# A change to a kernel

A Trainium2 kernel in raw Bass. Each change is traced through the code before it is run; then its result is given, and at the end why.

## The inputs

From the reference program:

~~~python
D_MODEL = 2048
BATCH = 1
SEQ = 256
DEPTH = 1
CHUNK = 64
N_MEM = 256
POOL_WINDOWS = (2, 4, 8, 16)
POOL_GROUPS = len(POOL_WINDOWS)
POOL_WIDTH = D_MODEL
POOL_GROUP_DIM = POOL_WIDTH // POOL_GROUPS
SSD_EXPAND = 2
SSD_INNER = SSD_EXPAND * D_MODEL
SSD_HEAD_DIM = 64
SSD_HEADS = SSD_INNER // SSD_HEAD_DIM
SSD_GROUPS = 8
SSD_STATE = 128
SSD_CONV = 4
SSD_CONV_DIM = SSD_INNER + 2 * SSD_GROUPS * SSD_STATE
N_BRANCH = 2
IN_COLS = POOL_WIDTH + SSD_INNER + SSD_CONV_DIM + SSD_HEADS + N_BRANCH * D_MODEL
X_HEADS = 4
X_HEAD_DIM = 128
X_WIDTH = X_HEADS * X_HEAD_DIM
D_FF = 5632
EPS = 1e-6
kernel_name = "hybrid_pool_ssd_macaron_sandwich_block"
~~~

The reference program's inputs, by name, type and shape:

~~~text
x: float32 [1, 256, 2048]
mem: float32 [1, 256, 2048]
ffn1_pre_g: float32 [1, 2048]
ffn1_w1: float32 [1, 2048, 5632]
ffn1_w3: float32 [1, 2048, 5632]
ffn1_w2: float32 [1, 5632, 2048]
ffn1_post_g: float32 [1, 2048]
mix_pre_g: float32 [1, 2048]
w_in: float32 [1, 2048, 16448]
b_gate: float32 [1, 4096]
pool_w: float32 [1, 4, 512, 512]
pool_scale: float32 [1, 2048]
w_pool_out: float32 [1, 2048, 2048]
conv_w: float32 [1, 4, 6144]
conv_b: float32 [1, 6144]
dt_bias: float32 [1, 64]
a_log: float32 [1, 64]
d_skip: float32 [1, 64]
ssd_norm_g: float32 [1, 4096]
w_ssd_out: float32 [1, 4096, 2048]
w_mix_out: float32 [1, 2048, 2048]
mix_post_g: float32 [1, 2048]
xattn_pre_g: float32 [1, 2048]
mem_norm_g: float32 [1, 2048]
w_q: float32 [1, 2048, 512]
w_k: float32 [1, 2048, 512]
w_v: float32 [1, 2048, 512]
w_xo: float32 [1, 512, 2048]
xattn_post_g: float32 [1, 2048]
ffn2_pre_g: float32 [1, 2048]
ffn2_w1: float32 [1, 2048, 5632]
ffn2_w3: float32 [1, 2048, 5632]
ffn2_w2: float32 [1, 5632, 2048]
ffn2_post_g: float32 [1, 2048]
~~~

## The kernel

This version passes the check below. Parts that the changes do not touch are left out, as marked.

~~~python
from contextlib import ExitStack
import concourse.bass as bass
from concourse import mybir
ALU = mybir.AluOpType
ACT = mybir.ActivationFunctionType
F32 = mybir.dt.float32
F32R = mybir.dt.float32r
BF16 = mybir.dt.bfloat16
AX = mybir.AxisListType
P = 128
RING = 4
AHEAD = 3
CK = 2
# ... lines 14 to 21 left out
def hybrid_block(nc, x, mem, ffn1_pre_g, ffn1_w1, ffn1_w3, ffn1_w2, ffn1_post_g, mix_pre_g, w_in, b_gate,
# ... lines 23 to 26 left out
    _, S, D = x.shape
    DFF = ffn1_w1.shape[2]
    INNER = w_ssd_out.shape[1]
    CONV = conv_w.shape[2]
    HEADS = dt_bias.shape[1]
    GROUPS = (CONV - INNER) // 2 // P
    HPG = HEADS // GROUPS
    T = S // P
    KD = D // P
    M = NCOL // P
    NJ = D // NCOL
    NP = DFF // NCOL
    CD = KD // CK
    CF = DFF // P // CK
    CI = INNER // P // CK
    CX = NCOL // P // CK
# ... lines 43 to 87 left out
    def slot(name):
        return jobs[name][0] % 2
# ... lines 90 to 112 left out
    def use(k, name):
        return areas[k].index(name) + 1
    split_kinds = ("pre0", "pre1", "pre2", "pre3", "hidden", "merged", "mem")
    splits = {k: [n for n in areas[k] if isinstance(n, tuple) and n[0] in split_kinds] for k in (0, 1)}
    def high_use(k, name):
        return sum(1 if n[0] in ("hidden", "merged") else 2 for n in splits[k][:splits[k].index(name) + 1])
    def pre_use(k, name):
        return [n for n in splits[k] if n[0][:3] == "pre"].index(name) + 1
    with ExitStack() as ctx:
# ... lines 122 to 124 left out
        wh = at("wh", 16, [P, RING, CK, NCOL], F32R)
        wl = at("wl", 32, [P, RING, CK, NCOL], F32R)
        res = at("res", 48, [P, T, D])
        uh = at("uh", 64, [P, KD, S], F32R)
        ul = at("ul", 80, [P, KD, S], F32R)
        hidh = at("hidh", 96, [P, DFF // P, S], F32R)
        hidl = at("hidl", 140, [P, DFF // P, S], F32R)
# ... lines 132 to 156 left out
        E = at("E", 140, [P, HPG, 2 * P])
# ... lines 158 to 192 left out
        V = at("V", 148, [P, T, NCOL])
# ... lines 194 to 196 left out
        oh = at("oh", 172, [P, M, S], F32R)
        ol = at("ol", 176, [P, M, S], F32R)
        smax = at("smax", 180, [P, 4, T * X_HEADS])
        row_bc = at("row_bc", 200, [P, 2, NCOL])
        d_bc = at("d_bc", 204, [P, HEADS])
        ident = at("ident", 204.5, [P, P])
        tri = at("tri", 205, [P, P])
        cols = at("cols", 205.5, [P, 368])
        stat = at("stat", 206.9375, [P, 32])
        ssq_job = stat[:, 0:8].rearrange("p (t j) -> p t j", t=T)
# ... lines 207 to 213 stand in the diff
            return [(0, q) for q in range(a)] + [(1, 0), (1, 1)] + late + [(1, 2), (1, 3)]
        def updated(n, t, q):
            return updates_before(n) + halves_order(n).index((t, q)) + 1
        def updates_before(n):
            return sum(UPDATES[b] for b in UPDATES if b < n)
        def squares_before(n):
            return n * T
        G_COL = {"pre0": 0, "pre1": KD, "pre2": 2 * KD, "pre3": 3 * KD, "mem": 4 * KD}
        PS_COL, NG_COL, CW_COL, CB_COL = 5 * KD, 6 * KD, 8 * KD, 8 * KD + 192
        J = ctx.enter_context(nc.psum_tensor("J", [P, 2, T, NCOL], F32))
        A = ctx.enter_context(nc.psum_tensor("A", [P, 2, T, NCOL], F32))
        def tok(s):
            return J[:, s]
# ... lines 227 to 231 left out
        def sem(name):
            return ctx.enter_context(nc.semaphore(name))
        loaded = [sem(f"loaded{i}") for i in range(RING)]
        high = sem("high")
        low = sem("low")
        panels = sem("panels")
        used = sem("used")
        evacuated = [sem("evacuated0"), sem("evacuated1")]
        row_loaded = [sem("row_loaded0"), sem("row_loaded1")]
        t_ready = [sem("t_ready0"), sem("t_ready1")]
        t_high = [sem("t_high0"), sem("t_high1")]
        t_moved = [sem("t_moved0"), sem("t_moved1")]
# ... lines 244 to 249 stand in the diff
        rows_loaded = sem("rows_loaded")
        ident_loaded = sem("ident_loaded")
        consts_loaded = sem("consts_loaded")
        cols_ready = sem("cols_ready")
        job_squares = sem("job_squares")
        res_ready = sem("res_ready")
# ... lines 256 to 329 left out
        def act_moves(name):
            return 128 * (SHARED_MOVES.index(name) + 1)
# ... lines 332 to 337 left out
            return x.rearrange("p k (a n) -> p k a n", n=32)
        def by_block(x, t):
            return x.rearrange("p k (a t n) -> p k t a n", t=T, n=32)[:, :, t]
        def hraw_blocks(t):
            return by_block(hraw[:], t)
        def squares_of(name):
# ... lines 344 to 349 stand in the diff
        def panel(w, k, col):
            return w[k * CK * P:(k + 1) * CK * P, col].rearrange("(k p) n -> p k n", p=P)
        C1 = D + INNER
        C3 = C1 + CONV + HEADS
        W_IN = w_in[0]
        block = ctx.enter_context(nc.Block())
        @block.sync
        def _(sp):
            chunk = [0]
            def load(src, i=None, per=0, view=None, top=False):
                c = chunk[0]
                r = c % RING
                if i is not None or c >= RING:
                    sp.wait_ge(low, lin(c - RING + 1, i, per))
# ... lines 364 to 372 left out
            def load_x(k):
                xs = x[0].rearrange("(t p) d -> p t d", p=P)
                if k == 0:
                    c = slice(0, NCOL // 2)
                    sp.dma_start(res[:, :, c], xs[:, :, c]).then_inc(x_first, 16)
                elif k in (1, 2, 4, 5):
                    q = {1: 0, 2: 1, 4: 2, 5: 3}[k]
                    c = slice(q * NCOL + (NCOL // 2 if q == 0 else 0), (q + 1) * NCOL)
                    sp.dma_start(res[:, :, c], xs[:, :, c]).then_inc(x_loaded[q], 16)
# ... lines 382 to 439 left out
            for n in range(UPDATES[4]):
                t = 0 if n < 2 else 1
                c = slice(n * D // 2, (n + 1) * D // 2) if n < 2 else slice((n - 2) * NCOL, (n - 1) * NCOL)
                sp.wait_ge(res_ready, updates_before(4) + n + 1)
                sp.dma_start(out[0, t * P:(t + 1) * P, c], res[:, t, c]).then_inc(stored, 16)
            sp.wait_ge(stored, 16 * UPDATES[4])
        @block.gpsimd
        def _(pool):
# ... lines 448 to 485 left out
            pool.wait_ge(used, end(("down", 0, NJ - 1)))
# ... lines 487 to 494 left out
            pool.wait_ge(t_moved[1], use(1, "csT"))
# ... lines 496 to 511 left out
            for g in range(GROUPS):
# ... lines 513 to 515 left out
                if g < GROUPS - 1:
                    pool.wait_ge(seg_ready, g + 1)
                    pool.wait_ge(conv_done, CONVS.index(("x", 0)) + g + 1)
# ... lines 519 to 529 left out
            pool.wait_ge(used, end(("ssd_out", NJ - 1)))
# ... lines 531 to 545 left out
        def _(pe):
            chunk = [0]
            def take(i=None, per=0):
                c = chunk[0]
                pe.wait_ge(high, lin(c + 1, i, per))
                pe.wait_ge(low, lin(c + 1, i, per))
# ... lines 552 to 557 left out
            def token_chunks(name, xh, xl, ks, last_k, i=None, per=0, before=None):
                o = tok(slot(name))
                for k in ks:
                    if before is not None:
                        before(k)
                    r = take(i, per)
                    for kk in range(CK):
                        for t in range(T):
                            a, b = xh[:, k * CK + kk, t * P:(t + 1) * P], xl[:, k * CK + kk, t * P:(t + 1) * P]
                            nc.tensor.matmul(o[:, t], b, wh[:, r, kk], start=(k == 0 and kk == 0), stop=False)
                            nc.tensor.matmul(o[:, t], a, wh[:, r, kk], start=False, stop=False)
# ... lines 569 to 575 stand in the diff
                    for k, r in held:
                        for kk in range(CK):
                            a, b = xh[:, k * CK + kk, t * P:(t + 1) * P], xl[:, k * CK + kk, t * P:(t + 1) * P]
                            nc.tensor.matmul(o[:, t], b, wh[:, r, kk], start=(k == 0 and kk == 0), stop=False)
                            nc.tensor.matmul(o[:, t], a, wh[:, r, kk], start=False, stop=False)
# ... lines 581 to 586 stand in the diff
                o = feat(slot(name))
                for k in ks:
                    if before is not None:
                        before(k)
                    r = take(i, per)
                    for kk in range(CK):
                        a, b = xh[:, k * CK + kk], xl[:, k * CK + kk]
                        for m in range(M):
                            h, l = wh[:, r, kk, m * P:(m + 1) * P], wl[:, r, kk, m * P:(m + 1) * P]
                            nc.tensor.matmul(o[:, m], h, b, start=(k == 0 and kk == 0 and m % 2 == 0), stop=False,
                                             skip_group_check=True)
                            nc.tensor.matmul(o[:, m], h, a, start=False, stop=False, skip_group_check=True)
                            mm = nc.tensor.matmul(o[:, m], l, a, start=False,
                                                  stop=(k == last_k and kk == CK - 1), skip_group_check=True)
                    mm.then_inc(used, 1)
            def claim_area(k, name, i=None, per=1):
                n = use(k, name) - 1
                if n >= 1:
                    pe.wait_ge(t_moved[k], lin(n, i, per))
            def fill(o, src, n):
                for _ in range(n):
                    nc.tensor.matmul(o, src[:], src[:], start=True, stop=True)
            def pass_chunk(name, n, k, order, feature=False, after_first=lambda: None):
                c = chunk[0]
                r = c % RING
                chunk[0] += 1
                q = k // 2
                a, area_name = q % 2, (f"pre{n}", q)
                pe.wait_ge(high, c + 1)
                pe.wait_ge(t_high[a], high_use(a, area_name) - 1 + k % 2)
                for p, which in enumerate(order):
                    if which == "low_x" and k % 2 == 0:
                        pe.wait_ge(half_low[a], pre_use(a, area_name))
                    elif which == "low_x":
                        pe.wait_ge(t_moved[a], use(a, area_name))
                    elif which == "low_w":
                        pe.wait_ge(low, c + 1)
                    xs = ul if which == "low_x" else uh
                    ws = wl if which == "low_w" else wh
                    for kk in range(CK):
                        begin = k == 0 and kk == 0 and p == 0
                        if feature:
                            for m in range(M):
                                mm = nc.tensor.matmul(feat(slot(name))[:, m], ws[:, r, kk, m * P:(m + 1) * P], xs[:, k * CK + kk],
                                                      start=(begin and m % 2 == 0), stop=False, skip_group_check=True)
                        else:
                            for t in range(T):
                                mm = nc.tensor.matmul(tok(slot(name))[:, t], xs[:, k * CK + kk, t * P:(t + 1) * P], ws[:, r, kk],
                                                      start=begin, stop=False)
                    if p == 0:
                        after_first()
                mm.then_inc(used, 1)
            W_FIRST = ("high", "low_w", "low_x")
            X_FIRST = ("high", "low_x", "low_w")
            def turn(k, src):
                o = area(k)
                for m in range(M):
                    for t in range(T):
                        tr = nc.tensor.transpose(o[:, m, t * P:(t + 1) * P], src[:, t, m * P:(m + 1) * P], ident[:])
                tr.then_inc(t_ready[k], 1)
            def turn_res(n, qs):
                for q in qs:
                    if n == 0:
                        pe.wait_ge(x_loaded[q], 16)
                    else:
                        pe.wait_ge(res_ready, updates_before(n) + T * (q + 1))
                    claim_area(q % 2, (f"pre{n}", q))
                    turn(q % 2, res[:, :, q * NCOL:(q + 1) * NCOL])
            def turn_half(n, t, q):
                pe.wait_ge(res_ready, updated(n, t, q))
                if t == 0:
                    claim_area(q % 2, (f"pre{n}", q))
                for m in range(M):
                    c = slice(q * NCOL + m * P, q * NCOL + (m + 1) * P)
# ... lines 661 to 666 stand in the diff
                    for t in range(T):
# ... lines 668 to 681 stand in the diff
                pass_chunk(name, n, 2, X_FIRST, feature)
                pass_chunk(name, n, 3, X_FIRST, feature)
            def pre_wait(n):
                def before(k):
                    if k % 2 == 0:
                        q = k // 2
                        pe.wait_ge(t_moved[q % 2], use(q % 2, (f"pre{n}", q)))
                return before
            def turn_rows():
                pe.wait_ge(rows_loaded, 16 * 9)
                widths = (P, 96, 96, 48)
                for n, wd in enumerate(widths):
                    tr = nc.tensor.transpose(J[:, 1, 0, sum(widths[:n]):sum(widths[:n + 1])], rows[0:wd, n, :], ident[0:wd, 0:wd])
                tr.then_inc(cols_ready, 1)
            def ffn(f):
# ... lines 697 to 700 left out
                def pair(i=None):
# ... lines 702 to 704 left out
                    before = pre_wait(n) if i is None else None
# ... lines 706 to 722 left out
                pair()
                with pe.Fori(1, NP) as j:
                    pair(j)
                pe.wait_ge(hid_low, turned_before(f + 1))
                chunk[0] = first(("down", f, 0))
                for j in range(NJ):
                    name = ("down", f, j)
                    claim(name)
                    token_chunks(name, hidh, hidl, range(2), CF - 1)
                    if j == 0:
                        turn_hidden()
                    token_chunks(name, hidh, hidl, range(2, CF - 3), CF - 1)
                    pe.wait_ge(t_moved[0], use(0, ("hidden", f, NP - 1)))
# ... lines 736 to 742 stand in the diff
            pe.wait_ge(ident_loaded, 16)
            pe.wait_ge(first_row_loaded, 16)
            nc.tensor.transpose(J[:, 0, 0, 0:KD], rows[0:KD, 0, :], ident[0:KD, 0:KD]).then_inc(cols_ready, 1)
            fill(J[:, 1, 1, 0:P], ident, 2)
            turn_x_half(0)
            fill(J[:, 1, 1, 0:P], ident, 5)
            turn_x_half(1)
            fill(J[:, 1, 1, 0:P], ident, 1)
# ... lines 751 to 754 left out
            token_chunks("pin0", uh, ul, range(4, 7), CD - 1, before=pre_wait(1))
            pe.wait_ge(normed, 2)
            claim_area(0, "rbc")
            nc.tensor.matmul(A[:, 0, 0, 0:S], ones[:], diag[:].rearrange("p t n -> p (t n)"), start=True, stop=True).then_inc(t_ready[0], 1)
            token_chunks("pin0", uh, ul, range(7, CD), CD - 1, before=pre_wait(1))
# ... lines 760 to 764 left out
            for k in range(KD):
                nc.tensor.matmul(o, wdh[:, k], ul[:, k], start=(k == 0), stop=False)
                nc.tensor.matmul(o, wdh[:, k], uh[:, k], start=False, stop=False)
                mm = nc.tensor.matmul(o, wdl[:, k], uh[:, k], start=False, stop=(k == KD - 1))
            mm.then_inc(used, 1)
# ... lines 770 to 779 left out
            for t in range(T):
                tr = nc.tensor.transpose(A[:, 1, 0, t * HEADS:(t + 1) * HEADS], dt_rows[:, t * P:(t + 1) * P], ident[0:HEADS, 0:HEADS])
            tr.then_inc(t_ready[1], 1)
# ... lines 783 to 788 left out
            nc.tensor.matmul(A[:, 1, 1, 0:HEADS], upper[:], small[:, AV], start=True, stop=True).then_inc(t_ready[1], 1)
            token_chunks("pin1", uh, ul, range(7, CD), CD - 1)
            claim_area(1, "csT")
            nc.tensor.transpose(A[:, 1, 0, 0:P], small[:, CS:CS + T].rearrange("p t h -> p (t h)"), ident[:]).then_inc(t_ready[1], 1)
# ... lines 793 to 806 left out
            def cb(half, pair):
                pe.wait_ge(bc_silu, 2 * half + 2)
                claim_area(1, ("cb", 2 * half + pair))
                for q in range(2):
                    m = 2 * pair + q
                    nc.tensor.matmul(A[:, 1, q, 0:S], bT[:, m, 0:P], cT[:, m, :], start=True, stop=True)
                    mm = nc.tensor.matmul(A[:, 1, q, S:S + P], bT[:, m, P:S], cT[:, m, P:S], start=True, stop=True)
                mm.then_inc(t_ready[1], 1)
# ... lines 815 to 821 left out
            def ssd(i=None):
                pe.wait_ge(w_ready, lin(GROUPS, i, 1) if i is None else i)
                pe.wait_ge(xdt_ready, lin(GROUPS, i, 1) if i is None else i)
                pe.wait_ge(t_moved[0], use(0, ("mid", GROUPS - 1)) - 1 if i is None else lin(use(0, ("mid", 0)) - 3, i, 2))
                nc.tensor.matmul(A[:, 0, 0], mid[:], Xrem[:], start=True, stop=True).then_inc(t_ready[0], 1)
                pe.wait_ge(t_moved[1], use(1, ("Y", GROUPS - 1)) - 1 if i is None else lin(use(1, ("Y", 0)) - 2, i, 1))
                for h in range(HPG):
                    c = slice(h * HEAD_DIM, (h + 1) * HEAD_DIM)
                    nc.tensor.matmul(A[:, 1, 0, c], E[:, h, 0:P], Xdt[:, 0, c], start=True, stop=True)
                    mm = nc.tensor.matmul(A[:, 1, 1, c], E[:, h, P:2 * P], Xdt[:, 1, c], start=True, stop=True)
                mm.then_inc(t_ready[1], 1)
            def turn_x(i=None):
                pe.wait_ge(xc_silu, GROUPS if i is None else i)
                n = use(0, ("xT", 0)) - 1
                pe.wait_ge(t_moved[0], n + 2 * (GROUPS - 1) if i is None else lin(n - 2, i, 2))
                for t in range(T):
                    for m in range(M):
                        tr = nc.tensor.transpose(A[:, 0, t, m * P:(m + 1) * P], xc[:, m, t * P:(t + 1) * P], ident[:])
                tr.then_inc(t_ready[0], 1)
# ... lines 841 to 880 left out
            for j in range(NJ):
# ... lines 882 to 884 left out
                for k in range(CD):
                    if j == 0 and k == 3:
                        turn_merged(NJ - 1)
                    if j == 0 and k == CD - 2:
                        pe.wait_ge(t_moved[0], use(0, ("merged", NJ - 1)))
# ... lines 890 to 896 left out
            feature_chunks("q", uh, ul, range(0, 2), CD - 1, before=pre_wait(2))
            turn_res(2, (2, 3))
            feature_chunks("q", uh, ul, range(2, CD), CD - 1, before=pre_wait(2))
# ... lines 900 to 903 left out
            for t in range(T):
                claim_area(t, f"score{t}")
                for h in range(X_HEADS):
                    mm = nc.tensor.matmul(area(t)[:, h], qT[:, h, t * P:(t + 1) * P], kT[:, h], start=True, stop=True)
                mm.then_inc(t_ready[t], 1)
            token_chunks("v", memh, meml, range(1, 7), CD - 1)
            pe.wait_ge(probs_scaled, T)
            for mt in range(T):
                claim_area(mt, f"probT{mt}")
                for h in range(X_HEADS):
                    for t in range(T):
                        tr = nc.tensor.transpose(area(mt)[:, h, t * P:(t + 1) * P], prob[:, t, h, mt * P:(mt + 1) * P], ident[:])
                tr.then_inc(t_ready[mt], 1)
            last_by_half("v", memh, meml, CD)
            claim("attend")
            for mt in range(T):
                pe.wait_ge(t_moved[mt], use(mt, f"probT{mt}"))
            for mt in range(T):
                pe.wait_ge(v_moved, mt + 1)
                for h in range(X_HEADS):
                    mm = nc.tensor.matmul(feat(slot("attend"))[:, h], V[:, mt, h * P:(h + 1) * P], probT[:, mt, h],
                                          start=(mt == 0 and h % 2 == 0), stop=(mt == T - 1), skip_group_check=True)
                    if mt == T - 1 and h % 2 == 1:
                        mm.then_inc(attended, 1)
            pe.wait_ge(o_low, 1)
# ... lines 929 to 935 stand in the diff
                    pe.wait_ge(evacuated[slot("attend")], moved("attend"))
                token_chunks(("xo", j), oh, ol, range(1, CX), CX - 1)
            ffn(1)
            assert chunk[0] == NCH
        @block.scalar
        def _(act):
            at_chunk = [0]
            act.dma_start(ident[:], identity).then_inc(ident_loaded, 16)
            act.dma_start(rows[0:KD, 0, :], ffn1_pre_g[0].rearrange("(b p) -> b p", p=P)).then_inc(first_row_loaded, 16)
            def advance(i=None, per=0):
                c = at_chunk[0] + AHEAD
                at_chunk[0] += 1
                if c < NCH:
                    r = c % RING
                    act.wait_ge(loaded[r], lin(16 * (c // RING + 1), i, 16 * per // RING))
                    if i is not None or c >= RING:
                        act.wait_ge(used, lin(c - RING + 1, i, per))
                    nc.scalar.activation(wh[:, r], raw[:, r], ACT.Copy).then_inc(high, 1)
# ... lines 954 to 957 left out
            def done(i=None, per=0):
                act.wait_ge(used, lin(at_chunk[0], i, per))
            def first_split(r):
                act.wait_ge(loaded[r], 16)
                nc.scalar.activation(wh[:, r], raw[:, r], ACT.Copy).then_inc(high, 1)
            roots = [0]
            def root(n, i=None, ap=slice(0, T)):
                act.wait_ge(var_ready, lin(n, i, 1))
                nc.scalar.activation(ss[:, ap], sv[:, ap], ACT.Sqrt).then_inc(root_ready, 1)
            def fetch_root(n):
                nc.scalar.activation(stat[:, 28 + n:29 + n], ident[:, 0:1], ACT.Sqrt)
            def next_root(ap=slice(0, T)):
                roots[0] += 1
                root(roots[0], None, ap)
            def job_square(name, n, col):
                if n >= 1:
                    act.wait_ge(job_squares, n)
                for t in range(T):
# ... lines 976 to 982 stand in the diff
                to(end(name) - 2)
                act.wait_ge(evacuated[slot(before)], moved(before))
                for t in range(T):
# ... lines 986 to 993 stand in the diff
                    act.wait_ge(var_ready, roots[0])
# ... lines 995 to 1000 stand in the diff
                area_high(k, gain, dst, range(M))
            def area_high(k, gain, dst, ms):
                for m in ms:
                    a = nc.scalar.activation(dst[:, m], area(k)[:, m], ACT.Copy, scale=cols[:, gain + m:gain + m + 1])
                    if m % 2 == 1:
                        a.then_inc(t_high[k], 1)
            def pre_high(n, q):
                split_area(q % 2, (f"pre{n}", q), G_COL[f"pre{n}"] + q * M, uh[:, q * M:(q + 1) * M])
            def res_square(n, t):
# ... lines 1010 to 1013 left out
                else:
                    act.wait_ge(res_ready, updates_before(n + 1))
                nc.scalar.activation(F[:, t], res[:, t], ACT.Square, accum_out=ssq_res[:, t:t + 1]).then_inc(res_squares, 1)
            def pre_norm_behind(n, first_splits=lambda r: None):
                if n == 0:
                    act.wait_ge(x_half_turned, 1)
                    area_high(0, G_COL["pre0"], uh, range(0, 2))
                    first_splits(0)
                    act.wait_ge(t_ready[0], 1)
                    area_high(0, G_COL["pre0"], uh, range(2, M))
                    first_splits(1)
# ... lines 1025 to 1031 stand in the diff
                pre_high(n, 2)
                advance()
                if n == 0:
                    advance()
                pre_high(n, 3)
                advance()
# ... lines 1038 to 1042 left out
            def ffn(f):
# ... lines 1044 to 1057 left out
                def last_high():
                    act.wait_ge(t_ready[0], use(0, ("hidden", f, NP - 1)))
                    nc.scalar.activation(hidh[:, (NP - 1) * M:NP * M], area(0), ACT.Copy).then_inc(t_high[0], 1)
                c0 = first(("gate", f, 0))
                def pair(i=None):
# ... lines 1063 to 1070 left out
                pair()
                with act.Fori(1, NP) as j:
                    pair(j)
                d0 = first(("down", f, 0))
# ... lines 1075 to 1077 left out
                fetch_root(1 + f)
                for j in range(NJ - 1):
                    to(end(("down", f, j)))
                    done()
                    if j >= 1:
                        job_square(("down", f, j), squares_of(("down", f, j)), slice(j, j + 1))
# ... lines 1084 to 1090 stand in the diff
            pre_norm_behind(0, first_split)
            ffn(0)
            pre_norm_behind(1)
            def tokens_out(name, dst, i=None, per=0):
                n = f_number(name)
                act.wait_ge(used, lin(end(name), i, per))
                if n >= 1 or i is not None:
                    act.wait_ge(f_turned, lin(n, i, 1))
                for t in range(T):
                    a = nc.scalar.activation(dst[:, t], tok(slot(name))[:, t], ACT.Copy, scale=sr_u[:, t:t + 1])
# ... lines 1101 to 1115 left out
            act.wait_ge(t_moved[1], use(1, "dt"))
            nc.scalar.activation(dtw[:, EX:EX + T], dtw[:, DTR:DTR + T], ACT.Abs).then_inc(dt_func, 1)
            act.wait_ge(dt_func, 2)
            nc.scalar.activation(dtw[:, EX:EX + T], dtw[:, EX:EX + T], ACT.Exp, scale=-1.0).then_inc(dt_func, 1)
# ... lines 1120 to 1122 left out
            def pool_high(g):
                act.wait_ge(pooled_ready, g + 1)
                if g >= 1:
                    act.wait_ge(used, end(f"pw{g - 1}"))
                nc.scalar.activation(poolh[:], win_a[:], ACT.Copy).then_inc(pooled_high, 1)
# ... lines 1128 to 1187 left out
            def finish_z(g0, i=None):
                act.wait_ge(used, lin(end(("z", g0)), i, 2 * CD))
# ... lines 1190 to 1196 left out
            def x_copy(g0, i=None):
                act.wait_ge(t_ready[0], lin(use(0, ("xT", g0)), i, 2))
                nc.scalar.activation(X[:], A[:, 0], ACT.Copy).then_inc(t_moved[0], 1)
# ... lines 1200 to 1262 left out
            for j in range(NJ):
# ... lines 1264 to 1270 left out
                else:
                    to(nxt + 3)
                    act.wait_ge(t_ready[0], use(0, ("merged", j)))
                    nc.scalar.activation(uh[:, j * M:(j + 1) * M], area(0), ACT.Copy).then_inc(t_high[0], 1)
            to(first(("mix_out", 0)) + 4)
            act.wait_ge(mem_loaded, 16)
            for t in range(T):
                if t >= 1:
                    act.wait_ge(mem_squares, t)
                nc.scalar.activation(mem_junk[:], memx[:, t], ACT.Square, accum_out=ssq_res[:, t:t + 1]).then_inc(mem_squares, 1)
# ... lines 1281 to 1299 left out
            nc.scalar.activation(k_raw[:], tok(slot("k")), ACT.Copy).then_inc(evacuated[slot("k")], 1)
# ... lines 1301 to 1309 left out
            nc.scalar.activation(qT[:], feat(slot("q")), ACT.Copy).then_inc(evacuated[slot("q")], 1)
# ... lines 1311 to 1320 left out
            for mt in range(T):
                act.wait_ge(t_ready[mt], use(mt, f"probT{mt}"))
                nc.scalar.activation(probT[:, mt], area(mt), ACT.Copy).then_inc(t_moved[mt], 1)
            to(end("v"))
            act.wait_ge(half_done, half("v"))
            nc.scalar.activation(V[:, 0], tok(slot("v"))[:, 0], ACT.Copy).then_inc(v_moved, 1)
            done()
            nc.scalar.activation(V[:, 1], tok(slot("v"))[:, 1], ACT.Copy).then_inc(v_moved, 1)
            act.wait_ge(v_moved, T)
            act.sem_inc(evacuated[slot("v")], 1)
            for b in range(2):
                act.wait_ge(attended, b + 1)
                nc.scalar.activation(oh[:, 2 * b:2 * b + 2], feat(slot("attend"))[:, 2 * b:2 * b + 2], ACT.Copy).then_inc(o_high, 1)
            for j in range(NJ):
                if j == 0:
# ... lines 1336 to 1342 stand in the diff
                job_square(("xo", j), squares_of(("xo", j)), col=slice(j, j + 1))
            pre_norm_behind(3)
            ffn(1)
        @block.vector
        def _(dve):
            at_chunk = [0]
# ... lines 1349 to 1354 left out
            def advance(i=None, per=0):
                c = at_chunk[0] + AHEAD
                at_chunk[0] += 1
                if c < NCH:
                    r = c % RING
                    dve.wait_ge(high, lin(c + 1, i, per))
                    nc.vector.tensor_tensor(wl[:, r], raw[:, r], wh[:, r].bitcast(F32), ALU.subtract).then_inc(low, 1)
# ... lines 1362 to 1365 left out
            def done(i=None, per=0):
                dve.wait_ge(used, lin(at_chunk[0], i, per))
            def first_split(r):
                dve.wait_ge(high, r + 1)
                nc.vector.tensor_tensor(wl[:, r], raw[:, r], wh[:, r].bitcast(F32), ALU.subtract).then_inc(low, 1)
            roots = [0]
            def inv_root(total, n_elem, ap=slice(0, T)):
                roots[0] += 1
                nc.vector.tensor_scalar(sv[:, ap], total, 1.0 / n_elem, EPS, ALU.mult, ALU.add).then_inc(var_ready, 1)
# ... lines 1375 to 1383 left out
            def gain_product(name, i, col):
                row_wait(name, i)
                nc.vector.tensor_tensor(F[:, :, col], tok(slot(name)),
                                        row_bc[:, slot(name)].unsqueeze(1).to_broadcast([P, T, NCOL]),
                                        ALU.mult).then_inc(evacuated[slot(name)], 1)
            def post_var(factor):
                link(nc.vector.tensor_reduce(ssum, ssq_job, AX.X, ALU.add))
                f = factor ** -2
                nc.vector.tensor_scalar(sv, ssum, f / D, f * EPS, ALU.mult, ALU.add).then_inc(var_ready, 1)
            def update(n, t, c):
                nc.vector.scalar_tensor_tensor(out=res[:, t, c], in0=F[:, t, c], scalar=sr[:, t:t + 1], in1=res[:, t, c],
                                               op0=ALU.mult, op1=ALU.add).then_inc(res_ready, 1)
            def post_norm(n, last_name, pause=lambda: None):
# ... lines 1397 to 1401 left out
                for q in range(NJ):
                    for t in range(T):
                        update(n, t, slice(q * NCOL, (q + 1) * NCOL))
                    if q == 1:
                        pause()
            def partial(factor):
                f = factor ** -2
                link(nc.vector.tensor_reduce(ssum, ssq_job[:, :, 0:NJ - 1], AX.X, ALU.add))
# ... lines 1410 to 1415 stand in the diff
                col = slice((NJ - 1) * NCOL, D)
                def quarter(t, q):
                    update(n, t, slice(q * NCOL, (q + 1) * NCOL))
                def gain(t):
                    if t == 0:
                        row_wait(name)
                    g = nc.vector.tensor_tensor(F[:, t, col], tok(slot(name))[:, t], row_bc[:, slot(name)], ALU.mult)
# ... lines 1423 to 1431 left out
                for t in range(T):
                    dve.wait_ge(half_squares, T * HALF_NORMS.index(n) + t + 1)
                    if n not in T0_FIRST:
                        gain(t)
                        inverse(t)
                        if t == 0:
                            for q in range(2):
                                update(n, t, slice(q * D // 2, (q + 1) * D // 2))
                        else:
                            for q in range(NJ):
                                quarter(t, q)
                    elif t == 0:
                        inverse(t)
                        for q in range(NJ - 1):
                            quarter(0, q)
# ... lines 1447 to 1457 stand in the diff
                        quarter(1, 2)
                        gain(t)
                        lows(1)
                        advance()
                        quarter(1, 3)
                to(end(name))
            def low_area(k, name, gain, hi, dst, ms):
                for m in ms:
                    if m % 2 == 0:
                        dve.wait_ge(t_high[k], high_use(k, name) - 1 + m // 2)
                    l = nc.vector.scalar_tensor_tensor(out=dst[:, m], in0=area(k)[:, m], scalar=cols[:, gain + m:gain + m + 1],
                                                       in1=hi[:, m].bitcast(F32), op0=ALU.mult, op1=ALU.subtract)
                    if m == 1:
                        l.then_inc(half_low[k], 1)
                    elif m == M - 1:
                        l.then_inc(t_moved[k], 1)
            def pre_low(n, q, ms=range(M)):
                low_area(q % 2, (f"pre{n}", q), G_COL[f"pre{n}"] + q * M, uh[:, q * M:(q + 1) * M], ul[:, q * M:(q + 1) * M], ms)
            def pre_root(n):
                dve.wait_ge(res_squares, squares_before(n) + T)
                roots[0] += 1
                nc.vector.tensor_scalar(sv, ssq_res, 1.0 / D, EPS, ALU.mult, ALU.add).then_inc(var_ready, 1)
                dve.wait_ge(root_ready, roots[0])
            def pre_norm_behind(n, first_splits=lambda r: None):
# ... lines 1482 to 1494 left out
                if n == 0:
                    dve.wait_ge(cols_ready, 3)
                    nc.vector.tensor_copy(cols[:, KD:], J[:, 1, 0, KD:368]).then_inc(cols_ready, 1)
# ... lines 1498 to 1508 left out
            def turn_blocks(dst, src, done):
                for t in range(T):
                    tr = nc.vector.transpose(dst.rearrange("p c k t n -> p t k c n")[:, t], src[:, t].rearrange("p (k c n) -> p k c n", k=M, n=32))
                tr.then_inc(done, 1)
            def ffn(f):
# ... lines 1514 to 1524 left out
                def last_low():
                    dve.wait_ge(t_high[0], high_use(0, ("hidden", f, NP - 1)))
                    sl = slice((NP - 1) * M, NP * M)
                    nc.vector.tensor_tensor(hidl[:, sl], area(0), hidh[:, sl].bitcast(F32), ALU.subtract).then_inc(t_moved[0], 1)
                def pair(i=None):
# ... lines 1530 to 1556 left out
            nc.vector.tensor_copy(cols[:, 0:KD], J[:, 0, 0, 0:KD]).then_inc(cols_ready, 1)
# ... lines 1558 to 1562 left out
            def pool_window(g):
# ... lines 1564 to 1578 left out
                nc.vector.tensor_tensor(win_a[:], win_b[:], pool_x[:], ALU.subtract).then_inc(pooled_ready, 1)
            def pool_low(g):
                dve.wait_ge(pooled_high, g + 1)
                nc.vector.tensor_tensor(pooll[:], win_a[:], poolh[:].bitcast(F32), ALU.subtract).then_inc(pooled_low, 1)
# ... lines 1583 to 1620 left out
            dve.wait_ge(t_ready[0], use(0, "rbc"))
            nc.vector.tensor_copy(rbc[:], A[:, 0, 0, 0:S]).then_inc(t_moved[0], 1)
            to(end("pin0"))
            turn_tokens("pin0", f_raw)
            dve.wait_ge(t_moved[0], use(0, "rbc"))
# ... lines 1626 to 1628 left out
            nc.vector.tensor_tensor(dt_rows[:], J[0:HEADS, slot("dt"), 0, 0:S], rbc[0:HEADS], ALU.mult).then_inc(evacuated[slot("dt")], 1)
            to(end("dt") + 2)
            dve.wait_ge(mix_loaded, 64)
            dve.wait_ge(t_ready[1], use(1, "dt"))
            dtr, ab, ex, lg = (dtw[:, n:n + T] for n in (DTR, AB, EX, LG))
            dtv, av = (small[:, n:n + T] for n in (DTV, AV))
            nc.vector.tensor_tensor(dtr, A[:, 1, 0, 0:T * HEADS].rearrange("p (t h) -> p t h", t=T),
                                    dtb_bc[:].unsqueeze(1).to_broadcast([P, T, HEADS]), ALU.add).then_inc(t_moved[1], 1)
# ... lines 1637 to 1649 left out
            nc.vector.scalar_tensor_tensor(out=av, in0=dtv, scalar=-1.0, in1=small[:, EA].unsqueeze(1).to_broadcast([P, T, HEADS]),
                                           op0=ALU.mult, op1=ALU.mult).then_inc(a_ready, 1)
# ... lines 1652 to 1656 left out
            dve.wait_ge(t_ready[1], use(1, "cs"))
            link(nc.vector.tensor_copy(small[:, REM], A[:, 1, 1, 0:HEADS]))
            nc.vector.tensor_copy(small[:, CS:CS + T], A[:, 1, 0, 0:T * HEADS].rearrange("p (t h) -> p t h", t=T)).then_inc(t_moved[1], 1)
            for g in range(3):
                to(end(f"pin{g + 1}"))
                turn_tokens(f"pin{g + 1}", f_raw)
                if g == 0:
                    dve.wait_ge(t_ready[1], use(1, "csT"))
                    nc.vector.tensor_copy(cst[:], A[:, 1, 0, 0:P]).then_inc(t_moved[1], 1)
# ... lines 1666 to 1674 left out
            with dve.Fori(0, NJ) as j:
# ... lines 1676 to 1690 left out
                nc.vector.tensor_tensor(F[:, :, bass.ds(j * NCOL, NCOL)], tok(slot(("pool_out", 0))), sig_a[:],
                                        ALU.mult).then_inc(merged, 1)
# ... lines 1693 to 1703 left out
            def cb_masked(half, pair):
                dve.wait_ge(t_ready[1], use(1, ("cb", 2 * half + pair)))
# ... lines 1706 to 1710 left out
                l.then_inc(t_moved[1], 1)
# ... lines 1712 to 1715 left out
            dve.wait_ge(t_moved[1], use(1, ("cb", 1)))
# ... lines 1717 to 1723 left out
            def finish_gate(g0, i=None):
                dve.wait_ge(t_ready[1], lin(use(1, ("Y", g0)), i, 1))
# ... lines 1726 to 1764 left out
            def group(i=None):
# ... lines 1766 to 1770 left out
                def subtract(hs):
# ... lines 1772 to 1984 left out
~~~

## The check

Each version is built for the chip and then run in the instruction-level simulator with its race detector on. The run must end, and the outputs must be finite and agree with the reference within bounds. A version can fail by a data race, a semaphore race, a deadlock, NaN or inf, wrong values, a read of memory that it has not written, or a refusal by the build. The simulator fills memory that was never written with NaN and refuses most reads of bytes that still belong to an earlier tile.

## Change 1, to the kernel above

~~~diff
--- before.py
+++ after.py
@@ -207,7 +207,7 @@
         ssum, sv, ss, sr, ssq_res, sr_u, sr_q, part = (stat[:, 8 + 2 * i:10 + 2 * i] for i in range(8))
         HALF_NORMS = (1, 3, 4)
         UPDATES = {1: NJ * T, 2: NJ * T, 3: NJ * T, 4: 2 + NJ}
-        T0_FIRST = {1: NJ, 3: NJ - 1}
+        T0_FIRST = {1: NJ - 1, 3: NJ - 1}
         def halves_order(n):
             a = T0_FIRST[n]
             late = [(0, q) for q in range(a, NJ)]
@@ -244,6 +244,9 @@
         x_loaded = [sem(f"x_loaded{q}") for q in range(4)]
         x_first = sem("x_first")
         x_half_turned = sem("x_half_turned")
+        lead_turned = sem("lead_turned")
+        lead_high = sem("lead_high")
+        lead_low = sem("lead_low")
         fill_ready = sem("fill_ready")
         half_low = [sem("half_low0"), sem("half_low1")]
         first_row_loaded = sem("first_row_loaded")
@@ -344,6 +347,9 @@
             stage = ("down", 0) if name[:2] == ("down", 0) else ("down", 1) if name[:2] == ("down", 1) else name[0]
             before = {("down", 0): 0, "mix_out": NJ - 1, "xo": 2 * NJ - 1, ("down", 1): 3 * NJ - 2}[stage]
             return before + name[-1]
+        LEADS = (1, 3)
+        def lead_pair(n, pair):
+            return 2 * LEADS.index(n) + pair + 1
         HALVES = {("down", 0, NJ - 1): 3, "v": 1, ("xo", NJ - 1): CX, ("down", 1, NJ - 1): 3}
         def half(name):
             return list(HALVES).index(name) + 1
@@ -569,7 +575,7 @@
                             mm = nc.tensor.matmul(o[:, t], a, wl[:, r, kk], start=False,
                                                   stop=(k == last_k and kk == CK - 1))
                     mm.then_inc(used, 1)
-            def last_by_half(name, xh, xl, n):
+            def last_by_half(name, xh, xl, n, lead=None):
                 o = tok(slot(name))
                 held = [(k, take()) for k in range(n - HALVES[name], n)]
                 for t in range(T):
@@ -581,6 +587,8 @@
                             mm = nc.tensor.matmul(o[:, t], a, wl[:, r, kk], start=False, stop=(k == n - 1 and kk == CK - 1))
                         if t == T - 1:
                             mm.then_inc(used, 1)
+                        if t == T - 1 and lead is not None and k == n - HALVES[name] + 1:
+                            turn_lead(lead, 0)
                     if t == 0:
                         mm.then_inc(half_done, 1)
             def feature_chunks(name, xh, xl, ks, last_k, i=None, per=0, before=None):
@@ -661,6 +669,35 @@
                     tr = nc.tensor.transpose(area(q % 2)[:, m, t * P:(t + 1) * P], res[:, t, c], ident[:])
                 if t == T - 1:
                     tr.then_inc(t_ready[q % 2], 1)
+            def turn_lead(n, t):
+                pe.wait_ge(res_ready, updated(n, t, 0))
+                if t == 0:
+                    claim_area(0, (f"pre{n}", 0))
+                for m in range(M):
+                    tr = nc.tensor.transpose(A[:, 0, t, m * P:(m + 1) * P], res[:, t, m * P:(m + 1) * P], ident[:])
+                tr.then_inc(lead_turned if t == 0 else t_ready[0], 1)
+            def half_pass(name, n, k, t, which, begin=False):
+                c = chunk[0] + k
+                r = c % RING
+                area_name = (f"pre{n}", 0)
+                if which == "low_w":
+                    pe.wait_ge(low, c + 1)
+                else:
+                    pe.wait_ge(high, c + 1)
+                if t == 0:
+                    pe.wait_ge(lead_low if which == "low_x" else lead_high, lead_pair(n, k))
+                elif which != "low_x":
+                    pe.wait_ge(t_high[0], high_use(0, area_name) - 1 + k)
+                elif k == 0:
+                    pe.wait_ge(half_low[0], pre_use(0, area_name))
+                else:
+                    pe.wait_ge(t_moved[0], use(0, area_name))
+                xs = ul if which == "low_x" else uh
+                ws = wl if which == "low_w" else wh
+                for kk in range(CK):
+                    mm = nc.tensor.matmul(tok(slot(name))[:, t], xs[:, k * CK + kk, t * P:(t + 1) * P], ws[:, r, kk],
+                                          start=begin and kk == 0, stop=False)
+                return mm
             def turn_x_half(h):
                 pe.wait_ge(x_loaded[0] if h else x_first, 16)
                 for m in range(2 * h, 2 * h + 2):
@@ -668,14 +705,22 @@
                         tr = nc.tensor.transpose(area(0)[:, m, t * P:(t + 1) * P], res[:, t, m * P:(m + 1) * P], ident[:])
                 tr.then_inc(t_ready[0] if h else x_half_turned, 1)
             def after_halves(name, n, feature=False):
-                idle = J[:, slot(name), 1, 0:P]
-                turn_half(n, 0, 0)
                 turn_half(n, 0, 1)
-                fill(idle, ident, 8)
-                turn_half(n, 1, 0)
-                fill(idle, ident, 5)
-                pass_chunk(name, n, 0, W_FIRST, feature, after_first=lambda: turn_half(n, 1, 1))
-                pass_chunk(name, n, 1, X_FIRST, feature)
+                half_pass(name, n, 0, 0, "high", begin=True)
+                half_pass(name, n, 0, 0, "low_w")
+                turn_lead(n, 1)
+                half_pass(name, n, 0, 0, "low_x")
+                half_pass(name, n, 1, 0, "high")
+                half_pass(name, n, 0, 1, "high", begin=True)
+                half_pass(name, n, 0, 1, "low_w")
+                turn_half(n, 1, 1)
+                half_pass(name, n, 1, 0, "low_x")
+                half_pass(name, n, 0, 1, "low_x").then_inc(used, 1)
+                half_pass(name, n, 1, 1, "high")
+                half_pass(name, n, 1, 1, "low_x")
+                half_pass(name, n, 1, 0, "low_w")
+                half_pass(name, n, 1, 1, "low_w").then_inc(used, 1)
+                chunk[0] += 2
                 for q in (2, 3):
                     for t in range(T):
                         turn_half(n, t, q)
@@ -736,7 +781,7 @@
                     if j < NJ - 1:
                         token_chunks(name, hidh, hidl, range(CF - 3, CF), CF - 1)
                     else:
-                        last_by_half(name, hidh, hidl, CF)
+                        last_by_half(name, hidh, hidl, CF, lead=1 if f == 0 else None)
                 chunk[0] = end(("down", f, NJ - 1))
             pe.wait_ge(fill_ready, 1)
             fill(J[:, 1, 1, 0:P], ones, 9)
@@ -929,7 +974,7 @@
             for j in range(NJ):
                 claim(("xo", j))
                 if j == NJ - 1:
-                    last_by_half(("xo", j), oh, ol, CX)
+                    last_by_half(("xo", j), oh, ol, CX, lead=3)
                     break
                 token_chunks(("xo", j), oh, ol, range(0, 1), CX - 1)
                 if j == 0:
@@ -976,7 +1021,13 @@
                     sq = nc.scalar.activation(A[:, 1, t], tok(slot(name))[:, t], ACT.Square, accum_out=ssq_job[:, t, col])
                 sq.then_inc(job_squares, 1)
             halved = [0]
-            def last_squares(name, factor):
+            def lead_high_copy(n, t, ms):
+                for m in ms:
+                    c = G_COL[f"pre{n}"] + m
+                    a = nc.scalar.activation(uh[:, m, t * P:(t + 1) * P], A[:, 0, t, m * P:(m + 1) * P], ACT.Copy, scale=cols[:, c:c + 1])
+                    if m % 2 == 1:
+                        a.then_inc(lead_high if t == 0 else t_high[0], 1)
+            def last_squares(name, factor, lead=None):
                 j = NJ - 1
                 f = factor ** -2
                 before = names[number(name) - 1]
@@ -986,8 +1037,11 @@
                     if t == 0:
                         act.wait_ge(half_done, half(name))
                     else:
+                        if lead == 1:
+                            act.wait_ge(lead_turned, LEADS.index(lead) + 1)
+                            lead_high_copy(lead, 0, range(0, 2))
                         act.wait_ge(used, end(name))
-                    nc.scalar.activation(tok(slot(before))[:, 0], tok(slot(name))[:, t], ACT.Square,
+                    nc.scalar.activation(tok(slot(before))[:, 1], tok(slot(name))[:, t], ACT.Square,
                                          accum_out=ssq_job[:, t, j:j + 1]).then_inc(half_squares, 1)
                     halved[0] += 1
                     roots[0] += 1
@@ -995,6 +1049,9 @@
                     act.wait_ge(half_squares, halved[0])
                     nc.scalar.activation(ss[:, t:t + 1], ssq_job[:, t, j:j + 1], ACT.Sqrt, bias=part[:, t:t + 1],
                                          scale=f / D).then_inc(root_ready, 1)
+                if lead is not None:
+                    act.wait_ge(lead_turned, LEADS.index(lead) + 1)
+                    lead_high_copy(lead, 0, range(2 if lead == 1 else 0, M))
                 to(end(name) - 1)
             def split_area(k, name, gain, dst):
                 act.wait_ge(t_ready[k], use(k, name))
@@ -1025,7 +1082,8 @@
                     pre_high(n, 1)
                     first_splits(2)
                 else:
-                    pre_high(n, 0)
+                    act.wait_ge(t_ready[0], use(0, (f"pre{n}", 0)))
+                    lead_high_copy(n, 1, range(M))
                     advance()
                     pre_high(n, 1)
                 advance()
@@ -1084,7 +1142,7 @@
                     else:
                         act.wait_ge(evacuated[slot(("up", f, 0))], moved(("up", f, NP - 1)))
                         job_square(("down", f, j), squares_of(("down", f, j)), slice(j, j + 1))
-                last_squares(("down", f, NJ - 1), 0.5)
+                last_squares(("down", f, NJ - 1), 0.5, lead=1 if f == 0 else None)
             act.wait_ge(ident_loaded, 16)
             fetch_root(0)
             act.wait_ge(cols_ready, 2)
@@ -1336,7 +1394,7 @@
                     to(end(("xo", 0)) - 1)
                     fetch_root(3)
                 if j == NJ - 1:
-                    last_squares(("xo", j), 1.0)
+                    last_squares(("xo", j), 1.0, lead=3)
                     break
                 to(end(("xo", j)))
                 done()
@@ -1410,6 +1468,22 @@
                 for t in range(T):
                     ap = slice(t, t + 1)
                     nc.vector.tensor_scalar(part[:, ap], ssum[:, ap], f / D, f * EPS, ALU.mult, ALU.add).then_inc(var_ready, 1)
+            def lead_low_copy(n, t, ms):
+                for m in ms:
+                    if t == 0 and m % 2 == 0:
+                        dve.wait_ge(lead_high, lead_pair(n, m // 2))
+                    elif t == T - 1 and m == 0:
+                        dve.wait_ge(t_high[0], high_use(0, (f"pre{n}", 0)))
+                    c = G_COL[f"pre{n}"] + m
+                    ts = slice(t * P, (t + 1) * P)
+                    l = nc.vector.scalar_tensor_tensor(out=ul[:, m, ts], in0=A[:, 0, t, m * P:(m + 1) * P], scalar=cols[:, c:c + 1],
+                                                       in1=uh[:, m, ts].bitcast(F32), op0=ALU.mult, op1=ALU.subtract)
+                    if t == 0 and m % 2 == 1:
+                        l.then_inc(lead_low, 1)
+                    elif m == 1:
+                        l.then_inc(half_low[0], 1)
+                    elif m == M - 1:
+                        l.then_inc(t_moved[0], 1)
             def post_halves(n, name, factor, lows=lambda q: None):
                 partial(factor)
                 to(end(name) - 2)
@@ -1447,11 +1521,15 @@
                         gain(t)
                         for q in range(NJ - 1, T0_FIRST[n]):
                             quarter(0, q)
+                        if n == 1:
+                            dve.wait_ge(lead_turned, LEADS.index(n) + 1)
+                            lead_low_copy(n, 0, range(0, 2))
                     else:
                         inverse(t)
                         quarter(1, 0)
                         quarter(1, 1)
-                        lows(0)
+                        lead_low_copy(n, 0, range(2 if n == 1 else 0, M))
+                        lead_low_copy(n, 1, range(M))
                         advance()
                         for q in range(T0_FIRST[n], NJ):
                             quarter(0, q)
~~~

### Trace

1. Hunks in order.
- `T0_FIRST[1]` goes from 4 to 3, which changes `halves_order(1)` and `updated`.
- Semaphores `lead_turned`, `lead_high` and `lead_low` are added, with helper `lead_pair`.
- `last_by_half` may call `turn_lead(lead, 0)` inside its t=1 pass.
- `turn_lead` and `half_pass` are new on PE. They touch `A[:, 0, t]`, `uh`, `ul` and `J[:, slot, t]`.
- `after_halves` loses its fills and two `pass_chunk` calls, and gains twelve half passes.
- ACT: `lead_high_copy` is new. The Square junk moves from `J[:, before, 0]` to `J[:, before, 1]`, and `pre_high(n, 0)` is replaced.
- DVE: `lead_low_copy` replaces `lows(0)`, with an early part for n=1.
- The callers pass lead=1 for the first down stage and lead=3 for xo.

2. Update order. With a=3 the list is (0,0),(0,1),(0,2),(1,0),(1,1),(0,3),(1,2),(1,3). For n=1, DVE issues quarters 0 to 2 at t=0. `range(NJ - 1, T0_FIRST[n])` is `range(3, 3)`, so nothing more is issued there. It then issues (1,0), (1,1), (0,3) from `range(3, 4)`, then (1,2) and (1,3). The eight updates agree with the list, and `gain(0)` still precedes (0,3).

3. Semaphore counts. `lead_high` rises at m=1 and m=3 of t=0, two per lead, so `lead_pair` gives 1, 2 for n=1 and 3, 4 for n=3. `lead_low` has the same counts. `lead_turned` rises once per lead. The t=1 copies add two to `t_high[0]`, as `area_high` did. They also add one to `half_low[0]` at m=1 and one to `t_moved[0]` at m=3. `t_ready[0]` rises once, from `turn_lead(n, 1)`. In `lead_low_copy` the first branch catches t=0, m=1, so `half_low` is not raised early. The counts close.

4. Can `turn_lead(1, 0)` block PE before the job ends? For n=1 it follows chunk CF-2 of t=1, and waits for update (0,0). That update needs `inverse(0)`, the t=0 Square and `half_done`, which PE raised after the t=0 pass. DVE's `to(end(name) - 2)` splits up to chunk index end, which needs used >= end-3. The three held chunks begin at end-3, so that count is already met. For xo, CX=2 and the call follows the last used increment. No cycle arises.

5. PE against DVE and ACT in `after_halves`, with first chunk c=end.
- `half_pass(0, 0, "high")` needs `lead_high` pair 0, which ACT raises without PE progress beyond `turn_lead(n, 0)`.
- "low_w" needs low >= end+1, already produced by `to(end-2)`.
- `turn_lead(n, 1)` needs (1,0), which DVE issues before its lead copies.
- t=0 "low_x" needs `lead_low` pair 0. For n=3 that follows (1,1) and still needs only ACT.
- High of chunk end+1 comes from ACT's `to(end(name) - 1)`, needing used >= end-2.
- The t=1 passes need ACT's copies, which wait for `t_ready[0]`, already signalled.
- The last low_w needs low >= end+2. DVE's `advance()` after the lead copies handles index end+1. It follows t=1 highs, which PE has enabled.

No wait points backwards.

6. Ring release. Chunk 0 has high, low_w and low_x at t=0, and the same at t=1, with `used` raised on the last. Chunk 1's six passes end on its own increment. Weights are not overwritten early. The offsets `chunk[0] + k`, then `chunk[0] += 2`, leave chunk 2 next.

7. Accumulation. Each `J[:, slot, t]` is one 2 KiB bank. `start=begin and kk == 0` fires once per bank, on chunk 0 high. No second group shares the bank, so every later pass adds. `half_pass` ignores `feature`. The n=3 consumer is the FFN gate, whose caller is left out. The feature call printed is "q" under n=2, which does not take this path.

8. Junk target. Does the Square into `J[:, before, 1]` meet PE's next job in that slot? The early t=0 passes write bank `[:, 0]`. The t=1 passes follow `turn_lead(n, 1)`, which waits for update (1,0). That needs `inverse(1)`, the root and the t=1 Square. ACT waits for `evacuated[slot(before)]` before the first junk write. This closes, and explains why the bank index moved. The claim before `after_halves` is in left-out lines.

9. `uh` and `ul`. The lead writes cover k 0..3, one token half each. Down jobs read `hidh`/`hidl` and xo reads `oh`/`ol`, so no open PE read uses these bytes. DVE reads `uh[:, m, ts]` only after `lead_high` or the full `t_high[0]`. PE reads each half after the matching count. Engines and memories are legal: transposes go to PSUM, and DVE has one PSUM input.

10. Layout of A. `area(0)` in the old form put m=0,1 in bank 0 and m=2,3 in bank 1. The new form puts t=0 wholly in bank `A[:, 0, 0]` and t=1 in `A[:, 0, 1]`. Writers and both readers use the new form. `turn_lead(n, 1)` writes the bank of t=1 while t=0 is read, so PE stays clear. `claim_area(0, ...)` covers the previous tenant, and pre q=2 claims after `t_moved[0]`.

11. Do ACT and DVE read one bank together? For t=1 DVE waits for `high_use(...)`, both pairs, so ACT has finished. For t=0 it waits only for pair 0 before m=0,1, while ACT's m=2,3 copy of the same bank has no wait on DVE. The Trainium skill's PSUM page says that two engines reading one bank and quadrant at once collide. So the order is by time only.

For n=1, DVE's two short copies start at once on `lead_high`. ACT first waits for PE's last t=1 chunk, then runs a 512-wide Square and a root before m=2. For n=3, DVE runs `inverse(1)` and two 512-wide updates after the root, while ACT runs four 128-wide copies from the same point. The ScalarE page gives about 0.3 µs each and the VectorE page more than 0.5 µs per fp32 two-input update. The windows probably stay apart, yet no semaphore enforces it. No data is written by either read, so it is not a byte race.

12. Weighing. Counts, update order, ring release, accumulation flags and the junk bank all close. The open point is step 11: a read against a read in `A[:, 0, 0]`, which fails only if the check demands a semaphore order between bank readers or the copies overlap. The riskiest new write, PE's t=1 half passes over the junk bank, is closed by `pe.wait_ge(res_ready, updated(n, t, 0))`. The forecast is a pass, with a bank conflict as the main alternative.

Verdict before the run: it passes the check (chance of passing: 62 in 100).

### Result

The version failed with a data race.

~~~text
PsumBankConflict: PSUM bank conflict (core 0): Activation READ(A) and the earlier DVE READ(A) both use PSUM bank 4, partitions 0-31, and nothing orders them: the earlier instruction is DVE instruction #362 and engine Activation is only synchronized with DVE instructions through #357.
Prior Instruction I-13874 : DVE TensorScalarPtr out=[dt.float32r@ul_54_set+256:[[4096, 128], [1, 128]]] in=[dt.float32@A_set+128:[[2048, 128], [1, 128]], dt.float32@cols_127_set+17:[[368, 128], [1, 1]], dt.float32@uh_53_set+256:[[4096, 128], [1, 128]]] op0=AluOpType.mult reverse0=False op1=AluOpType.subtract reverse1=False apply_transpose=False is_tensor_scalar_addr=False is_scalar_tensor_tensor=True is_tensor_tensor_scan=False negate_second_output=False  update:S[lead_low]++1
Current Instruction I-11551 : ACT Activation wait:S[lead_turned]>=1 out=[dt.float32r@uh_53_set+512:[[4096, 128], [1, 128]]] in=[dt.float32@A_set+256:[[2048, 128], [1, 128]], 0, dt.float32@cols_127_set+18:[[368, 128], [1, 1]], 0] func=ActivationFunctionType.Copy 
~~~

## Trying a fix

Step 11 found this: DVE #362, the `ul` write for t=0, m=1, and the ACT copy of m=2 both read PSUM bank 4, with ACT synchronized only through #357. Lead 1 needs an ACT wait on `lead_low`; lead 3 needs DVE to await both `lead_high` pairs.

~~~diff
--- before.py
+++ after.py
@@ -1052,4 +1052,6 @@
                 if lead is not None:
                     act.wait_ge(lead_turned, LEADS.index(lead) + 1)
+                    if lead == 1:
+                        act.wait_ge(lead_low, lead_pair(lead, 0))
                     lead_high_copy(lead, 0, range(2 if lead == 1 else 0, M))
                 to(end(name) - 1)
@@ -1472,5 +1474,5 @@
                 for m in ms:
                     if t == 0 and m % 2 == 0:
-                        dve.wait_ge(lead_high, lead_pair(n, m // 2))
+                        dve.wait_ge(lead_high, lead_pair(n, ms[-1] // 2))
                     elif t == T - 1 and m == 0:
                         dve.wait_ge(t_high[0], high_use(0, (f"pre{n}", 0)))
~~~

For lead 1 the bank's readers now alternate: ACT m=0,1, DVE m=0,1, ACT m=2,3, DVE m=2,3. For lead 3 ACT finishes all four copies first. DVE raises the awaited `lead_low` before it waits for the second half square, so no cycle forms, and no count changes. The remaining risk is a later conflict that the first one hid, in the new half passes or in memory whose earlier users are left out. A pass is more likely. Chance of passing: 77 in 100.

The patched version passed the check.

The run confirms that the two waits together pass the check; the patched version was not run on a chip. They cure the fault, and give up only overlap between DVE and ACT reads in `A[:, 0, 0]`. No run tested the lead 3 hunk alone, so its need rests on the code. Lead 3 could instead take the ACT wait on `lead_low`, put between its m=1 and m=2 copies, which would hold ACT behind DVE's first two t=1 updates.

## Why change 1 failed

The rule is that two engines reading one PSUM bank and quadrant need an order too. The message states it, and the Trainium skill's PSUM page adds that read with read raises `PSUM_COLLISION`, mostly with wrong data. Before the change, m=0,1 and m=2,3 lay in different banks, so `low_area` could run beside `area_high`. A chip is harmed whenever the reads overlap; how often they would was not run.

The trace in hindsight. Step 11 found the exact pair and the missing wait, then dropped it: "The windows probably stay apart, yet no semaphore enforces it." Step 12 turned that into a pass. Elapsed time was taken as an order, although the check runs with a race detector, which asks what orders the accesses, and step 12 itself named a bank conflict as the main alternative. "No data is written by either read" does not help either, since colliding reads can return wrong data.

The timing was also loose. For n=1 DVE's two copies need not "start at once on `lead_high`": `turn_lead(1, 0)` waits only for update (0,0), while updates (0,1) and (0,2) and `gain(0)` still stand before the copies in DVE's order, so they may start later and nearer to ACT's m=2. By the ScalarE page a 128-wide copy with a pointer scale costs about 0.39 µs, not 0.3. Four, less overlap, take about 1.26 µs, against about 1.38 µs for two DVE updates at the VectorE page's fp32 two-input rate, plus `inverse(1)`: a thin margin for n=3.

Step 10 noted the layout change without drawing its consequence for readers that had been kept apart by bank. Step 11 covers n=3 as well, where the patched version adds an order of its own.

Step 5 also says that DVE issues (1,0) before its lead copies. For n=1 that is false of m=0,1 of token half 0: `lead_low_copy(n, 0, range(0, 2))` stands in the t=0 branch, ahead of `quarter(1, 0)`. This makes no cycle, since ACT raises the `lead_high` it waits for before waiting on `used` for the job's end.

To carry over. When a change re-lays a PSUM tile so that pieces once in separate banks share one, recheck every pair of engines on that bank in the same quadrant, reads against reads included, and require a semaphore order between them whichever comes first, never a duration estimate.
